# A change to a kernel

A Trainium2 kernel in Tile. Each change is traced through the code before it is run; then its result is given, and at the end why.

## The inputs

From the reference program:

~~~python
D_MODEL = 1024
BATCH = 1
SEQ = 256
DEPTH = 1
MEM_LEN = 256
D_CONV = D_MODEL
CONV_KERNEL = 31
D_SHORT = D_MODEL
SHORT_KERNEL = 3
D_POOL = D_MODEL
POOL_WINDOWS = (2, 4, 8, 16)
N_POOL_GROUPS = 4
POOL_GROUP = D_POOL // N_POOL_GROUPS
N_BRANCHES = 3
D_IN_PROJ = 2 * D_CONV + 3 * D_SHORT + D_POOL + N_BRANCHES * D_MODEL
N_XHEADS = 4
XHEAD_DIM = D_MODEL // N_XHEADS
N_EXPERTS = 32
TOP_K = 4
D_EXPERT = D_MODEL
SWIGLU_LIMIT = 7.0
SWIGLU_ALPHA = 1.702
EXPERT_BLOCK = 128
DEEPNORM_ALPHA = float((2 * DEPTH) ** 0.25)
DEEPNORM_BETA = float((8 * DEPTH) ** -0.25)
LN_EPS = 1e-5
DEPTH_2 = 2
HEAD_DIM = 64
N_SB_HEADS = 8
N_MOBA_HEADS = 8
N_ATT_HEADS = N_SB_HEADS + N_MOBA_HEADS
ATT_W = N_ATT_HEADS * HEAD_DIM
SB_QBLOCK = 128
MOBA_BLOCK = 256
MOBA_TOPK = 3
MOBA_QBLOCK = 32
N_RET_HEADS = 4
RET_DK = D_MODEL // N_RET_HEADS
RET_DV = 2 * RET_DK
RET_QK_W = N_RET_HEADS * RET_DK
RET_V_W = N_RET_HEADS * RET_DV
RET_CHUNK = 128
D_FF = -(-8 * D_MODEL // 768) * 256
def setup_inputs(seed=0):
    out = dict(first_inputs(seed))
    for name, value in second_inputs(seed + 1).items():
        if name != "x":
            out[name + "_2"] = value
    return out
def setup_inputs(seed=0):
    import zlib
    import numpy as np
    out = dict(_drawn_inputs(seed))
    spreads = {}
    factors = {'mem_ln_g': 4.962,
     'mem_ln_b': 2.891,
     'ln_a_b': 4.214,
     'b_a_out': 3.791,
     'b_gu': 8.0,
     'b_down': 8.0,
     'ret_gn_2': 2.883}
    for name, (base, spread) in spreads.items():
        noise = np.random.default_rng([zlib.crc32(name.encode()), seed]).standard_normal(out[name].shape)
        drawn = base * np.exp(spread * noise) if base else spread * noise
        out[name] = __import__('jax').numpy.asarray(drawn.astype(out[name].dtype))
    for name, factor in factors.items():
        out[name] = (out[name] * factor).astype(out[name].dtype)
    return out
~~~

## The kernel

This version passes the check below. Parts that the changes do not touch are left out, as marked.

~~~python
import math
from collections import deque
from contextlib import ExitStack
import numpy as np
import concourse.bass as bass
import concourse.tile as tile
from concourse import mybir
from concourse._compat import with_exitstack
F32 = mybir.dt.float32
F32R = mybir.dt.float32r
I32 = mybir.dt.int32
AF = mybir.ActivationFunctionType
ALU = mybir.AluOpType
AX = mybir.AxisListType
PSUM = bass.MemoryType.PSUM
D = 1024
T = 256
NCH = 8
NE = 32
CAP = 64
DFF = 2816
NFF = DFF // 128
ALPHA = float(2.0 ** 0.25)
# ... lines 24 to 35 left out
TP = 7
# ... lines 37 to 46 left out
RB = 5
SCR = 256
PAT = (None, 'A', None, 'D', 'B', None, None, 'C', None)
# ... lines 50 to 58 left out
VECS = [
    ("mem_ln_g", 8), ("mem_ln_b", 8), ("b_in", 72), ("conv_a_w", 31 * 8), ("conv_a_b", 8),
    ("ln_a_g", 8), ("ln_a_b", 8), ("b_a_out", 8), ("conv_b_w", 24), ("pool_scale", 8),
    ("ln1_g", 8), ("ln1_b", 8), ("ln2_g", 8), ("ln2_b", 8), ("ln3_g", 8), ("ln3_b", 8),
# ... lines 63 to 73 left out
def _pack(slices):
# ... lines 75 to 77 left out
    a = np.stack(slices).reshape(-1, 16, 128, 256)
    return np.ascontiguousarray(a.transpose(0, 2, 1, 3)), n
def _blk(j):
    return slice(j * 256, (j + 1) * 256)
def _moba_cols():
# ... lines 83 to 88 left out
    return np.array(idx)
def host_layout(inp):
    A = {k: np.asarray(v) for k, v in inp.items()}
    r = {}
    def feat(v):
        return np.ascontiguousarray(v.T.reshape(NCH, 128, T).transpose(1, 0, 2))
    r["xT"] = feat(A["x"][0])
    r["memT"] = feat(A["mem"][0])
    cols = np.empty((128, NCOL), np.float32)
    for n, w in VECS:
        v = A[n]
        if n == "conv_a_w":
            c = v[0].reshape(31, 8, 128).transpose(2, 1, 0).reshape(128, 248)
        elif n == "conv_b_w":
            c = v[0].reshape(3, 8, 128).transpose(2, 1, 0).reshape(128, 24)
        else:
            c = v.reshape(w, 128).T
# ... lines 106 to 108 left out
    sec = {"a1": 0, "a2": 1, "gb": 2, "gc": 3, "v": 4, "pool": 5, "ga": 6, "gb_": 7, "gc_": 8}
    def wi(s, j):
        return _slices(win, slice(sec[s] * 1024 + j * 256, sec[s] * 1024 + j * 256 + 256))
# ... lines 112 to 116 left out
    for j in range(4):
        sl += wi("gc", j) + wi("v", j) + wi("gb", j)
    for g in range(4):
        sl += _slices(A["pool_w"][0, g], slice(0, 256))
# ... lines 121 to 129 left out
    r["wpre"], _ = _pack(sl)
    ada = A["ada_w_2"].transpose(1, 0, 2).reshape(1024, 12288)
    r["wadb"] = np.ascontiguousarray(ada.T.reshape(24, 4, 128, 1024).transpose(0, 2, 1, 3))
    r["cb"] = np.ascontiguousarray(np.broadcast_to(A["c_2"], (128, 1024)))
# ... lines 134 to 140 left out
    for rows in ((slice(512, 1024), slice(0, 512)) if FIRST else (slice(0, 512), slice(512, 1024))):
        for j in range(4):
            sl += _slices(A["att_w_o_2"][0][rows], _blk(j))
    def ffn(l):
        s = []
        gu = A["ffn_w_gate_up_2"][l]
        for j in range(11):
            s += _slices(gu, _blk(j)) + _slices(gu, _blk(11 + j))
        for j in range(4):
            s += _slices(A["ffn_w_down_2"][l], _blk(j))
        return s
    sl += ffn(0)
    ri = A["ret_w_in_2"][0]
    for h in range(4):
        for j in range(2):
            sl += _slices(ri, _blk(16 + 2 * h + j))
        sl += _slices(ri, _blk(h)) + _slices(ri, _blk(4 + h))
        for j in range(2):
            sl += _slices(ri, _blk(8 + 2 * h + j))
    for rows in (slice(0, 1536), slice(1536, 2048)):
        for j in range(4):
            sl += _slices(A["ret_w_o_2"][0][rows], _blk(j))
    sl += ffn(1)
# ... lines 164 to 171 stand in the diff
    later = -(k[:, None] > k[None, :]).astype(np.float32)
    earlier = (k[:, None] < k[None, :]).astype(np.float32)
    io = np.broadcast_to(np.arange(128, dtype=np.float32), (128, 128))
    r["cst4"] = np.ascontiguousarray(np.concatenate([earlier, io], axis=1))
    cst = [np.eye(128, dtype=np.float32)]
    ci = np.empty((4, 16), np.float32)
    for g, w in enumerate((2, 4, 8, 16)):
        ci[g] = 1.0 / np.minimum(np.arange(16) + 1, w)
    cst.append(np.broadcast_to(ci.reshape(1, 64), (128, 64)))
    r["cst"] = np.ascontiguousarray(np.concatenate(cst, axis=1).astype(np.float32))
    pos = np.arange(T, dtype=np.float32)
    k = np.arange(128)
    q = np.arange(128)
    def tables(dim, rows):
        inv = (np.float32(10000.0) ** (-np.arange(0, dim, 2, dtype=np.float32) / np.float32(dim))).astype(np.float32)
        ang = (pos[:, None] * inv[None, :]).astype(np.float32)
        c, s = np.cos(ang).T, np.sin(ang).T
        rep = rows // c.shape[0]
        return np.tile(c, (rep, 1)), np.tile(s, (rep, 1))
    cm, sm = tables(64, 128)
    cr, sr = tables(256, 128)
    caus = np.where(k[:, None] >= q[None, :], 0.0, NEG)
    strict = (k[:, None] < q[None, :])
    parts = [cm, sm, caus, 0.0 * caus, caus, strict, later]
    r["cst2"] = np.ascontiguousarray(np.concatenate([p.astype(np.float32) for p in parts], axis=1))
    r["cst3"] = np.ascontiguousarray(np.concatenate([cr, sr], axis=1).astype(np.float32))
    parts = []
    for h in range(4):
        lg = np.log1p(-(2.0 ** (-5.0 - h)))
        d = q[None, :] - k[:, None]
        d0 = np.where(d >= 0, np.exp(lg * np.maximum(d, 0)), 0.0)
        d1 = np.exp(lg * (d + 128))
        parts += [d0 / 16.0, d1 / 16.0]
    r["dec"] = np.ascontiguousarray(np.concatenate([p.astype(np.float32) for p in parts], axis=1))
    return {n: np.ascontiguousarray(v) for n, v in r.items()}
INS = ["xT", "memT", "cols", "wpre", "wadb", "cb", "wpost", "rw", "rb", "wgu", "wdn", "bgu", "bdn", "cst", "cst2", "cst3", "cst4", "dec"]
class Weights:
    GR = 4
    def __init__(self, B, dram, share):
        self.B, self.dram, self.share = B, dram, share
# ... lines 212 to 214 left out
        self.raw = {}
# ... lines 216 to 218 left out
    def load(self, g, parts=None):
        if parts is None and (g in self.raw or g >= self.dram.shape[0]):
            return
        if g not in self.raw:
            self.raw[g] = self.B.raw.tile([128, 16, 256], F32, tag="raw", name="wraw")
        n = 4 if g == 0 else 1
        for i in parts or range(n):
            w = slice(16 * i // n, 16 * (i + 1) // n)
            self.B.nc.sync.dma_start(self.raw[g][:, w], self.dram[g][:, w])
    def split(self, eng=None):
# ... lines 229 to 231 left out
        src = self.raw[g][:, s:s + self.GR, :]
# ... lines 233 to 239 left out
        self.ins = (nc.scalar.activation(wh, src, AF.Copy).ins,
                    (eng or nc.vector).tensor_tensor(wl, src, wh.bitcast(F32), op=ALU.subtract).ins)
        self.ready.append((wh, wl))
        self.j += self.GR
        if s + self.GR == 16:
            del self.raw[g]
# ... lines 246 to 259 left out
def program(ctx: ExitStack, tc: tile.TileContext, A, out, stop=None):
    nc = tc.nc
    B = Block()
    B.nc = nc
    B.tc = tc
    V, S, G, PE = nc.vector, nc.scalar, nc.gpsimd, nc.tensor
    cp = ctx.enter_context(tc.tile_pool(name="cp", bufs=1))
    B.raw = ctx.enter_context(tc.tile_pool(name="raw", bufs=RB))
    tp = ctx.enter_context(tc.tile_pool(name="tp", bufs=TP))
    ps = ctx.enter_context(tc.tile_pool(name="ps", bufs=4, space=PSUM))
    def tmp(shape=(128, 256), tag="t", dt=F32, bufs=None):
        return tp.tile(list(shape), dt, tag=tag, name="tmp_" + tag, bufs=bufs)
    def psum(shape, tag="mm", bufs=None):
        return ps.tile(list(shape), F32, tag=tag, name="ps_" + tag, bufs=bufs)
# ... lines 274 to 282 left out
    G.memset(mean, 1.0 / D)
# ... lines 284 to 289 left out
    ident, cinv = part(128), part(64)
    def col(name, c, w=1):
        return cols[:, COL[name] + c:COL[name] + c + w]
    S.activation(tmp((128, 1), tag="junk", bufs=2), eps5, AF.Sigmoid)
# ... lines 294 to 305 left out
    def pump(n):
        if not bg:
            return
        with paced() if pace[0] else ExitStack():
            for _ in range(min(n, len(bg))):
# ... lines 311 to 313 left out
    class Part:
        def __init__(self, st, XH, XL, width):
            self.st, self.XH, self.XL, self.width = st, XH, XL, width
            self.pts = [psum([128, width]) for _ in range(2)]
            self.k = 0
        def run(self, n):
            for k in range(self.k, self.k + n):
                wh, wl = self.st.next()
                for m in range(2):
                    w = slice(m * 128, m * 128 + 128)
# ... lines 324 to 327 left out
    def product(st, XH, XL, kcs, evac, taps=0, width=T, mid={}, rest=None, ahead=0):
        spare[0]()
        pts = [psum([128, width]) for _ in range(2)]
        n = len(kcs)
        with ExitStack() as es:
            for i, kc in enumerate(kcs):
# ... lines 334 to 336 left out
                for m in range(2):
                    w = slice(m * 128, m * 128 + 128)
# ... lines 339 to 353 left out
    def product_tok(st, XH, XL, kcs, evac, taps=0):
        spare[0]()
        pts = [psum([128, 256]) for _ in range(2)]
        n = len(kcs)
        for i, kc in enumerate(kcs):
            wh, wl = st.next()
            for t in range(2):
                x = slice(t * 128, t * 128 + 128)
# ... lines 362 to 375 left out
    def scaled(H, L, c, x, g):
        i = S.activation(H[:, c, :T], x, AF.Copy, scale=g)
# ... lines 378 to 383 left out
    def split(dst_h, dst_l, src):
        return (S.activation(dst_h, src, AF.Copy).ins,
                V.tensor_tensor(dst_l, src, dst_h.bitcast(F32), op=ALU.subtract).ins)
# ... lines 387 to 391 left out
    def spread(dst, v, E):
        for t in range(2):
            d = tmp((128, 128))
            if E is S:
                i = S.activation(d, ident, AF.Copy, scale=v[:, t:t + 1])
            else:
                i = E.tensor_scalar(d, ident, v[:, t:t + 1], None, op0=ALU.mult)
            j = PE.matmul(dst[:, t * 128:t * 128 + 128], ones, d, start=True, stop=True)
        return j.ins
    class Stat:
        def __init__(self, center):
# ... lines 403 to 405 left out
            self.t = tp.tile([128, 2, T], F32, tag="stat", name="stat", bufs=2)
# ... lines 407 to 426 left out
        def sums(self):
# ... lines 428 to 430 left out
            for i in range(1 + self.center):
                for t in range(2):
                    w = slice(128 * t, 128 * t + 128)
                    xs = [self.t[:, i, w]] + [x[i][:, w] for x in self.late]
                    for n, x in enumerate(xs):
                        i_ = PE.matmul(e[:, i, t:t + 1], x, mean[:, 0:1], start=(n == 0), stop=(n == 2))
            return i_.ins
        def roots(self, eps):
# ... lines 439 to 441 left out
            if self.center:
# ... lines 443 to 446 left out
                S.activation(rs, rs, AF.Sqrt, bias=eps)
# ... lines 448 to 451 left out
            else:
                S.activation(rs, e[:, 0], AF.Sqrt, bias=eps)
# ... lines 454 to 458 left out
    line = []
    def normal(src, dst, H, L, c, nm, g, b, func=None):
        mu, rs = nm
        x = src[:, c, :]
# ... lines 463 to 470 left out
        if func is not None:
            y = tmp(tag="n", bufs=NB)
            S.activation(y, t, func, bias=b)
            line.append(split(H[:, c, :], L[:, c, :], y)[1])
            return
        if H is not None:
            S.activation(H[:, c, :], t, AF.Identity, bias=b)
            line.append(V.scalar_tensor_tensor(L[:, c, :], t, b, H[:, c, :].bitcast(F32), op0=ALU.add, op1=ALU.subtract).ins)
        if dst is not None:
            if H is None and c % 2:
                S.activation(dst[:, c, :], t, AF.Identity, bias=b)
# ... lines 482 to 491 left out
    def silu_c(pool, after=None):
        cb = pool.tile([128, D], F32, tag="cb", name="cb")
# ... lines 494 to 498 left out
    def vector_ada(n=1):
        for _ in range(n):
            if vec[0] is None:
                if not late:
                    return
                vec[:] = [B.raw.tile([128, 4, D], F32, tag="raw", name="wadb"), 0, late.popleft()]
# ... lines 505 to 507 left out
            with paced():
# ... lines 509 to 513 left out
                if i == 3:
                    V.tensor_tensor(ADA[:, k - 3:k + 1], ADA[:, k - 3:k + 1], col("ada_b_2", k - 3, 4), op=ALU.add)
# ... lines 516 to 519 left out
    rc = cp.tile([128, 2, NE], F32, name="rc")
# ... lines 521 to 525 left out
    def gain(n):
        l, i = divmod(n, 2)
        V.scalar_tensor_tensor(gain_[:, n], mod[:, l, 1 + 3 * i], 1.0, col("norm_gains_2", 8 * n, 8), op0=ALU.add, op1=ALU.mult)
    def norm_constants():
        g, b = col("ln3_g", 0, 8), col("ln3_b", 0, 8)
        G.memset(sc[:, :, 0], 1.0 / D)
        V.scalar_tensor_tensor(sc[:, :, 1], g, 1.0 / D, g, op0=ALU.mult, op1=ALU.mult)
        V.scalar_tensor_tensor(sc[:, :, 2], g, 1.0 / D, b, op0=ALU.mult, op1=ALU.mult)
        V.scalar_tensor_tensor(sc[:, :, 3], b, 1.0 / D, b, op0=ALU.mult, op1=ALU.mult)
        p = psum([128, NCH, 4], tag="tp", bufs=2)
        PE.matmul(p, ones, sc, start=True, stop=True)
# ... lines 537 to 541 left out
    def router_constants():
        rw = tmp((128, NCH, NE))
        nc.sync.dma_start(rw, A["rw"])
        nc.sync.dma_start(rc[:, 1], A["rb"])
        rwb = tmp((128, NCH, NE))
        G.memset(rwx[:, :, NE:], 1.0 / D)
        for k in range(NCH):
            G.tensor_scalar(rwx[:, k, :NE], rw[:, k], col("ln2_g", k), None, op0=ALU.mult)
            G.tensor_scalar(rwb[:, k], rw[:, k], col("ln2_b", k), None, op0=ALU.mult)
        p = psum([128, 2, NE], tag="tp", bufs=2)
        for k in range(NCH):
            PE.matmul(p[:, 0], ones, rwx[:, k, :NE], start=(k == 0), stop=(k == NCH - 1))
# ... lines 554 to 558 left out
    pre = mid.enter_context(tc.tile_pool(name="pre", bufs=1, reuse_waits="tile"))
    with tc.tile_pool(name="wp", bufs=3, reuse_waits="tile") as wp:
        B.wp = wp
# ... lines 562 to 567 left out
        cvap = pre.tile([128, NCH * (T + 288)], F32, tag="B", name="cvap")
# ... lines 569 to 571 left out
        for h in range(2):
            s = slice(4 * h, 4 * h + 4)
# ... lines 574 to 577 left out
        def conv_ops(c):
            acc = CV[:, c, :]
            def first():
                S.activation(acc, ap_[:, c, 2:2 + T], AF.Identity, bias=col("conv_a_b", c), scale=col("conv_a_w", c * 31))
            bg.append(first)
            side = []
            def other(k):
                w = ap_[:, c, 2 + k:2 + k + T]
                t = tmp(tag="n", bufs=NB)
                S.activation(t, w, AF.Copy, scale=col("conv_a_w", c * 31 + k))
# ... lines 588 to 591 left out
            def tap(k):
                V.scalar_tensor_tensor(acc, ap_[:, c, 2 + k:2 + k + T], col("conv_a_w", c * 31 + k), acc, op0=ALU.mult, op1=ALU.add)
# ... lines 594 to 598 left out
        for j in range(4):
            a1 = []
            product(wst, XH, XL, R8, lambda m, p: a1.append(p), taps=TAPS[0])
            def glu(m, p, j=j):
                c = 2 * j + m
                sg = tmp()
                S.activation(sg, p, AF.Sigmoid, bias=col("b_in", 8 + c))
                V.scalar_tensor_tensor(ap_[:, c, 32:32 + T], a1[m], col("b_in", c), sg, op0=ALU.add, op1=ALU.mult)
# ... lines 607 to 614 left out
        for j in range(4):
            def pool_in(m, p, j=j):
                S.activation(up[:, m, 16:], p, AF.Identity, bias=col("b_in", 40 + 2 * j + m))
            product(wst, XH, XL, R8, pool_in, taps=TAPS[1])
            src = up
            for i in range(j + 1):
                sh = 1 << i
                d = wa[i % 2]
                G.tensor_tensor(d[:, :, 16:], src[:, :, 16:], src[:, :, 16 - sh:272 - sh], op=ALU.add)
                src = d
            pd = tmp((128, 2, T), tag="pd", bufs=2)
            win = 2 << j
            V.scalar_tensor_tensor(pd, src[:, :, 16:], 1.0 / win, up[:, :, 16:], op0=ALU.mult, op1=ALU.subtract)
            hd = tmp((128, 2, 16), tag="hd", bufs=2)
            G.tensor_tensor(hd, src[:, :, 16:32], cinv[:, 16 * j:16 * j + 16].unsqueeze(1).to_broadcast([128, 2, 16]), op=ALU.mult)
            G.tensor_tensor(pd[:, :, 0:16], hd, up[:, :, 16:32], op=ALU.subtract)
            split(PH[:, 2 * j:2 * j + 2], PL[:, 2 * j:2 * j + 2], pd)
        YH, YL = pair("D", F32R)
# ... lines 633 to 635 left out
        for j in range(4):
            gcs = []
            def gate_c(m, p, j=j):
                t = tmp()
                S.activation(t, p, AF.Identity, bias=col("b_in", 24 + 2 * j + m))
# ... lines 641 to 643 left out
            def v_bc(m, p, j=j):
                c = 2 * j + m
                q = cvp[m]
                V.scalar_tensor_tensor(q[:, 2:], p, col("b_in", 32 + c), gcs[m], op0=ALU.add, op1=ALU.mult)
                u = tmp()
                S.activation(u, q[:, 0:T], AF.Copy, scale=col("conv_b_w", c * 3))
                for k in (1, 2):
                    V.scalar_tensor_tensor(u, q[:, k:k + T], col("conv_b_w", c * 3 + k), u, op0=ALU.mult, op1=ALU.add)
                us.append(u)
            product(wst, XH, XL, R8, v_bc, taps=TAPS[2])
            def gate_b(m, p, j=j):
                c = 2 * j + m
                y = tmp()
                V.scalar_tensor_tensor(y, p, col("b_in", 16 + c), us[m], op0=ALU.add, op1=ALU.mult)
# ... lines 658 to 660 left out
        for g in range(4):
            def pw(m, p, g=g):
                c = 2 * g + m
                S.activation(M[:, c, :], p, AF.Copy, scale=col("pool_scale", c))
            product(wst, PH, PL, [2 * g, 2 * g + 1], pw, taps=TAPS[3])
        for j in range(4):
            def gcm(m, p, j=j):
                c = 2 * j + m
                sg = tmp()
                S.activation(sg, p, AF.Sigmoid, bias=col("b_in", 64 + c))
                G.tensor_tensor(M[:, c, :], M[:, c, :], sg, op=ALU.mult)
            product(wst, XH, XL, R8, gcm, taps=TAPS[4])
        MT = B.raw.tile([128, NCH, T], F32, tag="raw", name="MT")
        nc.scalar.dma_start(MT, A["memT"])
        st = Stat(True)
        for c in range(NCH):
            st.add(MT[:, c, :])
        for j in range(4):
# ... lines 679 to 684 left out
            def yb(m, p, j=j):
# ... lines 686 to 694 left out
        SG, KT = pair("D")
# ... lines 696 to 741 left out
        L1 = pre.tile([128, NCH, T + 2], F32R, tag="A", name="L1")
        columns(H1, L1, col("ln1_g", 0, 8), col("ln1_b", 0, 8))
        QT = SG
        st = Stat(True)
# ... lines 746 to 761 left out
        def scores(h):
# ... lines 763 to 766 left out
            mx = tmp((128, 2), tag="mx")
# ... lines 768 to 770 left out
            sm = tmp((128, 2), tag="sm")
# ... lines 772 to 797 left out
        bgu, tri, iota = moec[:, 0:512], moec[:, 512:640], moec[:, 640:768]
# ... lines 799 to 802 left out
        held = []
# ... lines 804 to 829 left out
        x2t = single().rearrange("p (t a) n -> p t (a n)", t=2)
        lp = [psum([128, 33], tag="st", bufs=2) for _ in range(2)]
        ssq = tp.tile([128, T], F32, tag="sq", name="ssq", bufs=2)
        for j in range(4):
# ... lines 834 to 861 left out
            with tc.issue_after(es_ins) if j == 3 else ExitStack():
                p = psum([128, 2, 2, 128], tag="tp", bufs=2)
                for m in range(2):
                    for t in range(2):
                        PE.transpose(p[:, t, m], X0[:, 2 * j + m, t * 128:t * 128 + 128], ident)
                S.activation(x2t[:, :, 256 * j:256 * j + 256], p.rearrange("p t m n -> p t (m n)"), AF.Copy)
        nmu, sd = tmp((128, 2), tag="nmu", bufs=1), tmp((128, 2), tag="rsd", bufs=1)
        m2 = tmp((128, 2), tag="mx")
        for t in range(2):
            V.tensor_scalar(nmu[:, t:t + 1], lp[t][:, NE:], -1.0, None, op0=ALU.mult)
        V.tensor_tensor(m2, nmu, nmu, op=ALU.mult)
        V.tensor_tensor(m2, es, m2, op=ALU.subtract)
        S.activation(sd, m2, AF.Sqrt, bias=eps5)
        V.reciprocal(sd, sd)
        L = cp.tile([128, 2, NE], F32, name="L")
        for t in range(2):
            V.scalar_tensor_tensor(L[:, t], rc[:, 0], nmu[:, t:t + 1], lp[t][:, :NE], op0=ALU.mult, op1=ALU.add)
        for t in range(2):
            V.scalar_tensor_tensor(L[:, t], L[:, t], sd[:, t:t + 1], rc[:, 1], op0=ALU.mult, op1=ALU.add)
        nb = tmp((128, 2), tag="sm")
        V.tensor_tensor(nb, nmu, sd, op=ALU.mult)
        S.activation(x2t[:, 0], x2t[:, 0], AF.Identity, scale=sd[:, 0:1], bias=nb[:, 0:1])
        G.tensor_scalar(x2t[:, 1], x2t[:, 1], nmu[:, 1:2], sd[:, 1:2], op0=ALU.add, op1=ALU.mult)
    sums = {}
    def stats(c):
        if c == 0:
# ... lines 888 to 894 left out
            sums["u"] = broad(B.raw, "raw")
# ... lines 896 to 906 left out
    def begin(n):
        if not lead:
            w = B.raw.tile([128, 2, 8, 256], F32, tag="raw", name="wfirst").bitcast(F32R)
# ... lines 910 to 917 left out
    with tc.tile_pool(name="moe", bufs=1, reuse_waits="tile") as mo:
        experts(tc, A, B, pre, mo, tmp, psum, X0, (ident, tri, iota, ones, mean), Stat, normal, col, eps5, L, x2t, nmu, sd, bgu, es_ins, stats, spread, norm_constants, begin)
# ... lines 920 to 924 left out
    with tc.tile_pool(name="wp2", bufs=3, reuse_waits="tile") as wp, tc.tile_pool(name="post", bufs=1, reuse_waits="tile") as post:
        B.wp = wp
# ... lines 927 to 954 left out
        held = []
        def modulated(st, n):
# ... lines 957 to 963 left out
            def fix(p, y=None):
# ... lines 965 to 968 left out
                also[:] = [i, S.activation(y, t, AF.Identity, bias=a[:, 0:1]).ins]
# ... lines 970 to 981 left out
        def gated_add(n, XH, XL, kcs, part=False, taps=0):
# ... lines 983 to 985 left out
            if n < 3 and not part:
                U = st.U = broad(B.raw, "raw")
# ... lines 988 to 998 left out
        def rotary(pts, cos, sin, dst):
            a, b, d, e = (tmp() for _ in range(4))
# ... lines 1001 to 1006 left out
        def ffn(st, n):
            modulated(st, n)
            with tc.tile_pool(name="ffn", bufs=1, reuse_waits="tile") as fp:
# ... lines 1010 to 1028 left out
        V.tensor_copy(s5, sums["all"].rearrange("p t k -> p k t"))
# ... lines 1030 to 1032 left out
        u = [tmp((128, 2), tag="u", bufs=8) for _ in range(6)]
        V.tensor_scalar(nmu3, s1, -1.0, None, op0=ALU.mult)
        V.tensor_tensor(u[0], s1, s1, op=ALU.mult)
        V.tensor_tensor(u[1], s2, u[0], op=ALU.subtract)
        S.activation(u[1], u[1], AF.Sqrt, bias=eps5)
        V.tensor_tensor(u[2], s4, nmu3, op=ALU.mult)
        V.scalar_tensor_tensor(u[2], u[2], 2.0, s3, op0=ALU.mult, op1=ALU.add)
# ... lines 1040 to 1042 left out
        V.tensor_tensor(u[2], u[2], rs3, op=ALU.mult)
        V.scalar_tensor_tensor(u[2], u[3], 2.0, u[2], op0=ALU.mult, op1=ALU.add)
        V.tensor_tensor(u[4], u[2], rs3, op=ALU.mult)
        root = S.activation(u[4], u[4], AF.Sqrt, bias=kc[:, 3:4]).ins
        V.reciprocal(rm3, u[4])
        V.tensor_tensor(rr3, rm3, rs3, op=ALU.mult)
        nmb = tmp(tag="mu", bufs=1)
        nmc, rrc, rmc, rsc = (psum([128, T], tag=t, bufs=2) for t in ("tp", "st", "st", "tp"))
# ... lines 1051 to 1059 left out
        def fix3(p, y=None):
# ... lines 1061 to 1064 left out
            if F3:
                i = V.tensor_tensor(t, t, rrc, op=ALU.mult).ins
                w = tmp()
                j = S.activation(w, rmc, AF.Identity, scale=a[:, 1:2], bias=a[:, 2:3]).ins
# ... lines 1069 to 1073 left out
            also[:] = [i, S.activation(y, t, AF.Identity, bias=a[:, 2:3]).ins]
            return y
        def chain3():
            def h0(c):
# ... lines 1078 to 1080 left out
                w, v = (tmp(tag="n", bufs=NB) for _ in range(2))
                S.activation(w, rmc, AF.Identity, scale=k12[:, 1, c:c + 1], bias=mod[:, 0, 0, c:c + 1])
# ... lines 1083 to 1086 left out
            def back(c):
                x = X0[:, c, :]
                if BK:
                    G.tensor_tensor(x, x, rsb, op=ALU.mult)
                    S.activation(x, x, AF.Identity, scale=col("ln3_g", c), bias=col("ln3_b", c))
                else:
                    V.scalar_tensor_tensor(x, x, col("ln3_g", c), rsb, op0=ALU.mult, op1=ALU.mult)
                    G.tensor_scalar(x, x, col("ln3_b", c), None, op0=ALU.add)
# ... lines 1095 to 1115 left out
        with tc.tile_pool(name="att", bufs=1, reuse_waits="tile") as at:
            c2 = at.tile([128, A["cst2"].shape[1]], F32, name="cst2")
# ... lines 1118 to 1120 left out
            OH = at.tile([128, NCH, T], F32R, name="OH")
            OL = at.tile([128, NCH, T], F32R, name="OL")
            def wide(tag="e", bufs=4):
                return at.tile([128, 384], F32, tag=tag, bufs=bufs, name=tag)
# ... lines 1125 to 1136 left out
            strict2 = strict.unsqueeze(1).to_broadcast([128, 2, 128])
            qkv = {}
            for half in (1, 0):
                qkv[half] = [at.tile([128, 4, T], F32, tag=n, bufs=2, name=n) for n in ("KT", "QT")] + [at.tile([128, 2, 512], F32, tag="VT", bufs=2, name="VT")]
            def project(n, half, taps):
                KT, QT, VT = qkv[half]
                if n != "v":
                    dst = {"k": KT, "q": QT}[n]
                    for j in range(2):
                        into = None
                        if half == 0:
                            def ev(m, p, dst=dst, j=j):
                                S.activation(dst[:, 2 * j + m, :], p, AF.Copy, scale=0.125 if dst is QT else 1.0)
# ... lines 1150 to 1166 left out
            def sb_scores(h):
                c, x = divmod(h, 2)
                KT, QT, _ = qkv[0]
                row = slice(64 * x, 64 * x + 64)
                z = psum([128, 384], tag="tp", bufs=2)
                PE.matmul(z[:, 0:256], KT[row, c, 0:128], QT[row, c, :], start=True, stop=True)
                PE.matmul(z[:, 256:384], KT[row, c, 128:256], QT[row, c, 128:256], start=True, stop=True)
                az, sp = wide("az", AZ), tmp((128, 384), tag="pd", bufs=2)
                S.activation(az, z, AF.Abs)
                S.activation(az, az, AF.Exp, scale=-1.0)
                S.activation(az, az, AF.Ln, bias=1.0)
# ... lines 1178 to 1193 left out
            def mb_scores(h):
                g, r = divmod(h, 4)
                KT, QT, _ = qkv[1]
                row = slice(32 * r, 32 * r + 32)
                sp_ = psum([128, 384], tag="tp", bufs=2)
                for i in range(2):
                    PE.matmul(sp_[:, 0:128], QT[row, 2 * g + i, 0:128], KT[row, 2 * g + i, 0:128], start=(i == 0), stop=(i == 1))
                for i in range(2):
                    PE.matmul(sp_[:, 128:384], QT[row, 2 * g + i, 128:256], KT[row, 2 * g + i, :], start=(i == 0), stop=(i == 1))
                s = wide("az", AZ)
                mx = tmp((128, 2), tag="mx")
                sm = tmp((128, 2), tag="sm")
                for q in range(2):
                    w = slice(128 * q, 128 + 256 * q)
                    V.tensor_tensor_reduce(s[:, w], sp_[:, w], caus3[:, w], 0.125, 8.0 * NEG, op0=ALU.add, op1=ALU.max, accum_out=mx[:, q:q + 1])
                V.tensor_scalar(mx, mx, -1.0, None, op0=ALU.mult)
                for q in range(2):
                    w = slice(128 * q, 128 + 256 * q)
                    last_exp[0] = S.activation(s[:, w], s[:, w], AF.Exp, bias=mx[:, q:q + 1], accum_out=sm[:, q:q + 1])
                V.reciprocal(sm, sm)
                for q in range(2):
                    w = slice(128 * q, 128 + 256 * q)
                    G.tensor_scalar(s[:, w], s[:, w], sm[:, q:q + 1], None, op0=ALU.mult)
                state[h] = s
            def mb_turn(h):
                s = state.pop(h)
                pT = psum([128, 384], tag="st", bufs=2)
                for b in range(3):
                    PE.transpose(pT[:, 128 * b:128 * b + 128], s[:, 128 * b:128 * b + 128], ident)
# ... lines 1223 to 1254 left out
        st = ffn(st, 1)
# ... lines 1256 to 1258 left out
        with tc.tile_pool(name="ret", bufs=1, reuse_waits="tile") as rt:
# ... lines 1260 to 1264 left out
            def retain(h, QR, KR, vt, sg):
# ... lines 1266 to 1271 left out
                def inner():
                    ip = psum([128, 384], tag="tp", bufs=2)
# ... lines 1274 to 1279 left out
                def outer(t):
                    p = psum([128, 512], tag="tp", bufs=2)
# ... lines 1282 to 1288 left out
                    if t == 1:
                        sd = tmp((128, 2), tag="sm")
                        S.activation(sd, mv[:, :, 1], AF.Sqrt, bias=eps5)
                        V.reciprocal(sd, sd)
                        for i in range(2):
                            on[i] = tmp((128, 512), tag="pd", bufs=2)
                            V.tensor_scalar(on[i], got[i], mv[:, i, 0:1], sd[:, i:i + 1], op0=ALU.subtract, op1=ALU.mult)
                def turn(i2):
                    p = psum([128, 2, T], tag="st", bufs=2)
                    for m in range(2):
                        for t in range(2):
                            f = (2 * i2 + m) * 128
                            PE.transpose(p[:, m, 128 * t:128 * t + 128], on[t][:, f:f + 128], ident)
                    for m in range(2):
                        i = 2 * i2 + m
                        x = tmp()
                        V.scalar_tensor_tensor(x, p[:, m, :], col("ret_gn_2", 4 * h + i), sg[:, i, :], op0=ALU.mult, op1=ALU.mult)
                        split(OH[:, 4 * h + i, :], OL[:, 4 * h + i, :], x)
                bg.extend([inner, lambda: outer(0), lambda: outer(1), lambda: turn(0), lambda: turn(1)])
# ... lines 1308 to 1334 left out
        st = ffn(st, 3)
        nm = st.finish(eps6)
        for c in range(NCH):
            y = tmp()
            V.scalar_tensor_tensor(y, X0[:, c, :], col("final_norm_2", c), nm[1], op0=ALU.mult, op1=ALU.mult)
            nc.sync.dma_start(out[:, c, :], y)
def experts(tc, A, B, pre, mo, tmp, psum, X0, consts, Stat, normal, col, eps5, L, x2t, nmu, sd, bgu, es_ins, stats, spread, norm_constants, begin):
    nc = tc.nc
    V, S, G, PE = nc.vector, nc.scalar, nc.gpsimd, nc.tensor
    ident, tri, iota, ones, mean = consts
    def small(shape, name, dt=F32):
        return mo.tile(list(shape), dt, name=name)
    raws = {}
    turn_raw = [0, 0]
    once = ExitStack()
    head = once.enter_context(tc.tile_pool(name="head", bufs=1, reuse_waits="tile"))
    def raw(shape, name):
        if turn_raw[0] == KH:
            turn_raw[0] += 1
            turn_raw[1] = 1
            return head.tile(shape, F32, name=name)
        tag = PAT[(turn_raw[0] - turn_raw[1]) % len(PAT)]
        turn_raw[0] += 1
        if tag:
            return pre.tile(shape, F32, tag=tag, name=name)
        return B.raw.tile(shape, F32, tag="raw", name=name)
    def load(i):
# ... lines 1362 to 1381 stand in the diff
    def biased(i, banks, js=range(4)):
        for j in js:
            banks.append(psum([128, 512]))
            for x in range(2):
                o = 4 * (2 * i + x) + j
                PE.matmul(banks[j][row[x]], ident[:, o:o + 1].to_broadcast([128, CAP]), bgu, start=True, stop=False)
        return banks
    first_banks = []
    with tc.issue_after(es_ins):
        biased(0, first_banks, range(3))
    m8 = small([128, 2, 8], "m8")
    gt = small([128, 2, NE], "gt")
    eq = small([128, 2, NE], "eq")
    rank = small([128, 2, NE], "rank")
    cnt = small([128, 2], "cnt")
    need = small([128, 2], "need")
    nmx = small([128, 2], "nmx")
    ex = small([128, 2, NE], "ex")
    for t in range(2):
        V.max(m8[:, t, :], L[:, t, :])
    fourth = m8[:, :, 3:4].to_broadcast([128, 2, NE])
    V.tensor_tensor(eq, L, fourth, op=ALU.is_equal)
    V.tensor_tensor(gt, L, fourth, op=ALU.is_gt)
    V.tensor_scalar(nmx, m8[:, :, 0], -1.0, None, op0=ALU.mult)
    for t in range(2):
        S.activation(ex[:, t, :], L[:, t, :], AF.Exp, bias=nmx[:, t:t + 1])
    V.tensor_reduce(cnt, gt, axis=AX.X, op=ALU.add)
    V.tensor_scalar(need, cnt, -1.0, float(4), op0=ALU.mult, op1=ALU.add)
    for t in range(2):
        V.tensor_tensor_scan(rank[:, t, :], ones[:, :NE], eq[:, t, :], 0.0, op0=ALU.mult, op1=ALU.add)
    mask = small([128, 2, NE], "mask")
    for t in range(2):
        V.scalar_tensor_tensor(mask[:, t, :], rank[:, t, :], need[:, t:t + 1], eq[:, t, :], op0=ALU.is_le, op1=ALU.mult)
    V.tensor_tensor(mask, mask, gt, op=ALU.add)
    pp = psum([128, 3, NE], tag="tp", bufs=2)
# ... lines 1417 to 1423 left out
    posm = small([128, 2, NE], "posm")
    V.scalar_tensor_tensor(posm, pp[:, 0:2, :], 1.0, mask, op0=ALU.add, op1=ALU.mult)
    pos_ins = V.tensor_scalar(posm, posm, -1.0, None, op0=ALU.add).ins
    gates = small([128, 2, NE], "gates")
    sm = small([128, 2], "sm")
    with tc.issue_after(pos_ins):
        V.tensor_tensor(ex, ex, mask, op=ALU.mult)
    V.tensor_reduce(sm, ex, axis=AX.X, op=ALU.add)
    V.reciprocal(sm, sm)
    for t in range(2):
        V.tensor_scalar(gates[:, t, :], ex[:, t, :], sm[:, t:t + 1], None, op0=ALU.mult)
    def gather(i, then=None):
        e = slice(2 * i, 2 * i + 2)
        St, GS = (tmp((128, 2, 2, CAP)) for _ in range(2))
        for t in range(2):
            with tc.issue_after(pos_ins):
                V.tensor_tensor(St[:, t], iota[:, :CAP].unsqueeze(1).to_broadcast([128, 2, CAP]),
                            posm[:, t, e].unsqueeze(2).to_broadcast([128, 2, CAP]), op=ALU.is_equal)
            G.tensor_tensor(GS[:, t], St[:, t], gates[:, t, e].unsqueeze(2).to_broadcast([128, 2, CAP]), op=ALU.mult)
        xs = mo.tile([128, NCH, 2 * CAP], F32, tag="xs", name="xs")
        for h in range(2):
            p = psum([128, 4, 2 * CAP], tag="tp", bufs=2)
            with tc.issue_after(then(xs)) if h and then else ExitStack():
                for k in range(4):
                    f = (4 * h + k) * 128
                    for t in range(2):
                        PE.matmul(p[:, k, :], x2t[:, t, f:f + 128], St[:, t].rearrange("p e s -> p (e s)"), start=(t == 0), stop=(t == 1))
            for k in range(4):
                f = 4 * h + k
                if k % 2:
                    V.tensor_scalar(xs[:, f, :], p[:, k, :], col("ln2_g", f), col("ln2_b", f), op0=ALU.mult, op1=ALU.add)
                else:
                    S.activation(xs[:, f, :], p[:, k, :], AF.Identity, scale=col("ln2_g", f), bias=col("ln2_b", f))
        return xs, GS
    def gate_up(banks, xs, r, ks):
        for k in ks:
            for j in range(4):
                for x in range(2):
                    i_ = PE.matmul(banks[j][row[x]], xs[:, k, row[x]], r["g", k][:, x, 512 * j:512 * j + 512], start=False, stop=(k == NCH - 1))
        return i_.ins
    oh = {0: gather(0, lambda xs: gate_up(first_banks, xs, raws[0], range(2)))}
# ... lines 1465 to 1469 left out
    def residual():
# ... lines 1471 to 1475 left out
        for c in range(NCH):
            normal(X0, X0, None, None, c, (mu, b[:, 1]), col("ln2_g", c), col("ln2_b", c))
    def biases(bdn):
        gT = mo.tile([NE, T], F32, name="gT")
        p = psum([128, T], tag="tp", bufs=2)
        for t in range(2):
            PE.transpose(p[:NE, t * 128:t * 128 + 128], gates[:, t, :], ident)
        V.tensor_copy(gT, p[:NE, :])
        for c in range(NCH):
            p = psum([128, T], tag="tp", bufs=2)
            PE.matmul(p, bdn[:, c * 128:c * 128 + 128], gT, start=True, stop=True)
            V.scalar_tensor_tensor(acc[:, c, :], X0[:, c, :], ALPHA, p, op0=ALU.mult, op1=ALU.add)
    def swiglu(banks, act):
        for h in range(2):
            g, s, u = (tmp((128, 512), tag=t, bufs=b) for t, b in (("pd", 2), ("stat", 2), ("pd2", 1)))
            V.tensor_scalar(g, banks[h], 7.0, None, op0=ALU.min)
            S.activation(s, g, AF.Sigmoid, scale=1.702)
            V.tensor_scalar(u, banks[2 + h], 7.0, -7.0, op0=ALU.min, op1=ALU.max)
            G.tensor_tensor(g, g, s, op=ALU.mult)
            V.scalar_tensor_tensor(act[:, 512 * h:512 * h + 512], u, 1.0, g, op0=ALU.add, op1=ALU.mult)
    def turn(act, actT):
        for q in range(2):
            p = psum([128, 4, 128], tag="tp", bufs=2)
            for i in range(4):
                k = 4 * q + i
                PE.transpose(p[:, i, :], act[:, k * 128:k * 128 + 128], ident)
            V.tensor_copy(actT[:, 4 * q:4 * q + 4, :], p)
    def combine(Y, GST, cs=range(4), done=None):
        for c in cs:
            p = psum([128, 2, T], tag="tp", bufs=2)
            for m in range(2):
                PE.matmul(p[:, m, :], Y[:, (2 * c + m) * 128:(2 * c + m) * 128 + 128], GST, start=True, stop=True)
            V.tensor_tensor(acc[:, 2 * c:2 * c + 2, :], acc[:, 2 * c:2 * c + 2, :], p, op=ALU.add)
            if done:
# ... lines 1510 to 1563 stand in the diff
        load(i)
        r = raws.pop(i)
        xs, GS = oh.pop(i)
        banks = first_banks if i == 0 else biased(i, [])
        gate_up(banks, xs, r, range(0 if i else 2, NCH))
        if i == 0:
            once.close()
            work = es.enter_context(tc.tile_pool(name="work", bufs=1, reuse_waits="tile"))
        act = work.tile([128, D], F32, tag="act", name="act")
        swiglu(banks, act)
        if i == 0:
            bdn = work.tile([NE, D], F32, tag="Y", name="bdn")
            nc.scalar.dma_start(bdn, A["bdn"])
            oh[1] = gather(1)
        if i == 1:
            biases(bdn)
            norm_constants()
        if prev is not None:
            combine(*prev)
        if i == 3:
            load(i + 1)
            rv = nc.values_load(mosti[0:1, 0:1], min_val=0, max_val=T)
            with tc.If(rv > CAP):
                overflow(work)
        if 0 < i < NE // 2 - 1:
            oh[i + 1] = gather(i + 1)
        gst = psum([128, T], tag="tp", bufs=2)
        for t in range(2):
            PE.transpose(gst[:, t * 128:t * 128 + 128], GS[:, t].rearrange("p e s -> p (e s)"), ident)
        GST = tmp()
        V.tensor_copy(GST, gst)
        actT = work.tile([128, NCH, 128], F32, tag="actT", name="actT")
        turn(act, actT)
        if i == 0:
            residual()
        yb = [psum([128, 512], tag="st", bufs=2) for _ in range(2)]
        Y = work.tile([128, D], F32, tag="Y", name="Y")
        last_pair = i == NE // 2 - 1
# ... lines 1602 to 1608 stand in the diff
                    for c in range(4) if SK == 7 else range(4 * (k - SK) // (8 - SK), 4 * (k - SK + 1) // (8 - SK)):
                        stats(c)
            S.activation(Y[:, 512 * j:512 * j + 256], yb[j][:, :256], AF.Copy)
            V.tensor_copy(Y[:, 512 * j + 256:512 * j + 512], yb[j][:, 256:])
        if last_pair:
            begin(BG[0])
            combine(Y, GST, range(2, 3), stats)
            begin(BG[1])
            combine(Y, GST, range(3, 4), stats)
            begin(BG[2])
        prev = (Y, GST)
    es.close()
def kernel(**inputs):
    import concourse.bacc as bacc
    from concourse.bass_utils import run_bass_kernel_spmd
    arrays = host_layout(inputs)
    nc = bacc.Bacc("TRN2", target_bir_lowering=False, num_devices=1, dynamic_dma_scratch_size=SCR)
    aps = {n: nc.dram_tensor(f"in_{n}", arrays[n].shape, F32, kind="ExternalInput").ap() for n in INS}
    out = nc.dram_tensor("out_y", (128, NCH, T), F32, kind="ExternalOutput").ap()
    with tile.TileContext(nc, schedule_with_timeline_sim=True) as tc:
        program(tc, aps, out)
    r = run_bass_kernel_spmd(nc, [{f"in_{n}": arrays[n] for n in INS}], core_ids=[0])
    y = np.asarray(r.results[0]["out_y"])
    return np.ascontiguousarray(y.transpose(1, 0, 2).reshape(1, D, T).transpose(0, 2, 1))
~~~

## The check

Each version is built for the chip and then run in the instruction-level simulator with its race detector on. The run must end, and the outputs must be finite and agree with the reference within bounds. A version can fail by a data race, a semaphore race, a deadlock, NaN or inf, wrong values, a read of memory that it has not written, or a refusal by the build. The simulator fills memory that was never written with NaN and refuses most reads of bytes that still belong to an earlier tile. Tile gives a tile its slot at its first write; tiles of one tag take their slots in the order in which the code first writes them, while other ready work may be reordered; a deadlock over slots is found when the kernel is built.

## Change 1, to the kernel above

~~~diff
--- before.py
+++ after.py
@@ -164,8 +164,8 @@
     r["wpost"], _ = _pack(sl)
     r["rw"] = np.ascontiguousarray(A["router_w"][0].reshape(8, 128, NE).transpose(1, 0, 2))
     r["rb"] = np.ascontiguousarray(np.broadcast_to(A["router_b"][0][None], (128, NE)))
-    r["wgu"] = A["w_gu"][0]
-    r["wdn"] = A["w_down"][0]
+    r["wgu"] = np.ascontiguousarray(A["w_gu"][0].reshape(NE // 2, 2, NCH, 128, 2 * D).transpose(0, 2, 3, 1, 4))
+    r["wdn"] = np.ascontiguousarray(A["w_down"][0].reshape(NE // 2, 2, 2, 4, 128, 2, 512).transpose(0, 5, 2, 4, 3, 1, 6))
     r["bgu"] = np.ascontiguousarray(A["b_gu"][0].reshape(NE * 4, 512))
     r["bdn"] = np.ascontiguousarray(A["b_down"][0])
     k = np.arange(128)
@@ -1362,20 +1362,17 @@
         if i in raws or i >= NE // 2:
             return
         r = {}
-        e = slice(2 * i, 2 * i + 2)
         for k in range(NCH):
             r["g", k] = raw([128, 2, 2 * D], "wgu")
-            nc.sync.dma_start(r["g", k], A["wgu"][e, 128 * k:128 * k + 128].rearrange("x p n -> p x n"))
+            nc.sync.dma_start(r["g", k], A["wgu"][i, k])
         for j in range(2):
             for h in range(2):
-                r["d", j, h] = raw([128, 2, 4, 512], "wdn")
+                r["d", j, h] = raw([128, 4, 2, 512], "wdn")
                 if 2 * i + h < 2 * WD or not j:
-                    for x in range(2):
-                        nc.sync.dma_start(r["d", j, h][:, x], A["wdn"][2 * i + x, 512 * h:512 * h + 512, 512 * j:512 * j + 512].rearrange("(k p) n -> p k n", p=128))
+                    nc.sync.dma_start(r["d", j, h], A["wdn"][i, j, h])
                 else:
                     for k in range(4):
-                        o = 512 * h + 128 * k
-                        nc.sync.dma_start(r["d", j, h][:, :, k], A["wdn"][e, o:o + 128, 512 * j:512 * j + 512].rearrange("x p n -> p x n"))
+                        nc.sync.dma_start(r["d", j, h][:, k], A["wdn"][i, j, h, :, k])
         raws[i] = r
     load(0)
     row = [slice(64 * x, 64 * x + 64) for x in range(2)]
@@ -1510,54 +1507,57 @@
                 done(2 * c)
                 done(2 * c + 1)
     def overflow(work):
-        with tc.For_i(0, NE, 1) as e:
-            pc, gc = tmp((128, 2, 1), tag="mx"), tmp((128, 2, 1), tag="sm")
-            V.tensor_copy(pc, posm[:, :, bass.ds(e, 1)])
-            V.tensor_copy(gc, gates[:, :, bass.ds(e, 1)])
-            bt = work.tile([4, 512], F32, tag="bo", name="bo")
-            nc.sync.dma_start(bt, A["bgu"].rearrange("(e j) n -> e j n", j=4)[bass.ds(e, 1)].rearrange("e j n -> (e j) n"))
-            xo = mo.tile([128, D], F32, tag="xs", name="xo")
-            act = work.tile([128, D], F32, tag="Y", name="acto")
-            at = work.tile([128, D], F32, tag="actT", name="ato")
-            actT = at.rearrange("p (k s) -> p k s", k=NCH)
-            def piece(src):
-                w = tmp((128, 512), tag="pd", bufs=2)
-                nc.sync.dma_start(w, src.rearrange("e p n -> (e p) n"))
-                return w
-            for r in range(2):
-                pr = tmp((128, 2, 1), tag="mx")
-                V.tensor_scalar(pr, pc, float(-(CAP + 128 * r)), None, op0=ALU.add)
-                So, Go = tmp((128, 2, 128)), tmp((128, 2, 128))
+        with tc.For_i(0, NE // 2, 1) as e:
+            for x in range(2):
+                overflow_of(work, e, x)
+    def overflow_of(work, e, x):
+        pc, gc = tmp((128, 2, 1), tag="mx"), tmp((128, 2, 1), tag="sm")
+        V.tensor_copy(pc, posm.rearrange("p t (i x) -> p t i x", x=2)[:, :, bass.ds(e, 1), x])
+        V.tensor_copy(gc, gates.rearrange("p t (i x) -> p t i x", x=2)[:, :, bass.ds(e, 1), x])
+        bt = work.tile([4, 512], F32, tag="bo", name="bo")
+        nc.sync.dma_start(bt, A["bgu"].rearrange("(e x j) n -> e x j n", x=2, j=4)[bass.ds(e, 1), x].rearrange("e j n -> (e j) n"))
+        xo = mo.tile([128, D], F32, tag="xs", name="xo")
+        act = work.tile([128, D], F32, tag="Y", name="acto")
+        at = work.tile([128, D], F32, tag="actT", name="ato")
+        actT = at.rearrange("p (k s) -> p k s", k=NCH)
+        def piece(src):
+            w = tmp((128, 512), tag="pd", bufs=2)
+            nc.sync.dma_start(w, src.rearrange("e p n -> (e p) n"))
+            return w
+        for r in range(2):
+            pr = tmp((128, 2, 1), tag="mx")
+            V.tensor_scalar(pr, pc, float(-(CAP + 128 * r)), None, op0=ALU.add)
+            So, Go = tmp((128, 2, 128)), tmp((128, 2, 128))
+            for t in range(2):
+                V.tensor_scalar(So[:, t, :], iota, pr[:, t, :], None, op0=ALU.is_equal)
+                V.tensor_scalar(Go[:, t, :], So[:, t, :], gc[:, t, :], None, op0=ALU.mult)
+            for k in range(NCH):
+                p = psum([128, 128], tag="tp", bufs=2)
                 for t in range(2):
-                    V.tensor_scalar(So[:, t, :], iota, pr[:, t, :], None, op0=ALU.is_equal)
-                    V.tensor_scalar(Go[:, t, :], So[:, t, :], gc[:, t, :], None, op0=ALU.mult)
-                for k in range(NCH):
-                    p = psum([128, 128], tag="tp", bufs=2)
-                    for t in range(2):
-                        PE.matmul(p, x2t[:, t, k * 128:k * 128 + 128], So[:, t, :], start=(t == 0), stop=(t == 1))
-                    S.activation(xo[:, k * 128:k * 128 + 128], p, AF.Identity, scale=col("ln2_g", k), bias=col("ln2_b", k))
-                gst = psum([128, T], tag="tp", bufs=2)
-                for t in range(2):
-                    PE.transpose(gst[:, t * 128:t * 128 + 128], Go[:, t, :], ident)
-                GST = tmp()
-                V.tensor_copy(GST, gst)
-                banks = [psum([128, 512]) for _ in range(4)]
+                    PE.matmul(p, x2t[:, t, k * 128:k * 128 + 128], So[:, t, :], start=(t == 0), stop=(t == 1))
+                S.activation(xo[:, k * 128:k * 128 + 128], p, AF.Identity, scale=col("ln2_g", k), bias=col("ln2_b", k))
+            gst = psum([128, T], tag="tp", bufs=2)
+            for t in range(2):
+                PE.transpose(gst[:, t * 128:t * 128 + 128], Go[:, t, :], ident)
+            GST = tmp()
+            V.tensor_copy(GST, gst)
+            banks = [psum([128, 512]) for _ in range(4)]
+            for j in range(4):
+                PE.matmul(banks[j], ident[0:4, j:j + 1].to_broadcast([4, 128]), bt, start=True, stop=False)
+            for k in range(NCH):
                 for j in range(4):
-                    PE.matmul(banks[j], ident[0:4, j:j + 1].to_broadcast([4, 128]), bt, start=True, stop=False)
-                for k in range(NCH):
-                    for j in range(4):
-                        w = piece(A["wgu"][bass.ds(e, 1), k * 128:k * 128 + 128, 512 * j:512 * j + 512])
-                        PE.matmul(banks[j], xo[:, k * 128:k * 128 + 128], w, start=False, stop=(k == NCH - 1))
-                swiglu(banks, act)
-                turn(act, actT)
-                yb = [psum([128, 512], tag="st", bufs=2) for _ in range(2)]
-                for k in range(NCH):
-                    for j in range(2):
-                        w = piece(A["wdn"][bass.ds(e, 1), k * 128:k * 128 + 128, 512 * j:512 * j + 512])
-                        PE.matmul(yb[j], actT[:, k, :], w, start=(k == 0), stop=(k == NCH - 1))
+                    w = piece(A["wgu"][bass.ds(e, 1), k, :, x, 512 * j:512 * j + 512])
+                    PE.matmul(banks[j], xo[:, k * 128:k * 128 + 128], w, start=False, stop=(k == NCH - 1))
+            swiglu(banks, act)
+            turn(act, actT)
+            yb = [psum([128, 512], tag="st", bufs=2) for _ in range(2)]
+            for k in range(NCH):
                 for j in range(2):
-                    V.tensor_copy(act[:, 512 * j:512 * j + 512], yb[j])
-                combine(act, GST)
+                    w = piece(A["wdn"][bass.ds(e, 1), j, k // 4, :, k % 4, x, :])
+                    PE.matmul(yb[j], actT[:, k, :], w, start=(k == 0), stop=(k == NCH - 1))
+            for j in range(2):
+                V.tensor_copy(act[:, 512 * j:512 * j + 512], yb[j])
+            combine(act, GST)
     es = ExitStack()
     prev = None
     for i in range(NE // 2):
@@ -1602,7 +1602,7 @@
         for j in range(2):
             for k in range(NCH):
                 for x in range(2):
-                    PE.matmul(yb[j][row[x]], actT[:, k, row[x]], r["d", j, k // 4][:, x, k % 4, :], start=(k == 0), stop=(k == NCH - 1))
+                    PE.matmul(yb[j][row[x]], actT[:, k, row[x]], r["d", j, k // 4][:, k % 4, x, :], start=(k == 0), stop=(k == NCH - 1))
                 if last_pair and j and k == 3:
                     combine(Y, GST, range(2))
                 if last_pair and j and k >= SK:
~~~

### Trace

1. Diff, hunk by hunk.
 - Host: `wgu` becomes a 5-D array and `wdn` a 7-D array; element counts are unchanged.
 - `load`: `e` is removed. Each `r["g", k]` is filled from `A["wgu"][i, k]`. The `r["d", j, h]` tile goes from `[128, 2, 4, 512]` to `[128, 4, 2, 512]`, with one DMA where there were two, or four per-`k` DMAs in the other branch.
 - `overflow`: the loop of 32 trips becomes 16 trips with a Python loop over `x`. The body moves to `overflow_of(work, e, x)` with new indices into `posm`, `gates`, `bgu`, `wgu` and `wdn`. Tags touched: mx, sm, t, pd, bo, xs, Y, actT; PSUM tags tp, mm, st.
 - Down matmul: the moving operand is indexed `[:, k % 4, x, :]`.

2. `wgu` on the host. The source is (32, 1024, 2048), as the old slices `[e, 128 * k:..]` with `2 * D` columns imply. The reshape gives (16, 2, 8, 128, 2048) = (i, x, k, p, n), and transpose (0, 2, 3, 1, 4) gives (i, k, p, x, n). `A["wgu"][i, k]` is therefore [128, 2, 2048], and element (p, x, n) is expert 2i+x, row 128k+p. The old rearrange "x p n -> p x n" named the same element. At i=0, k=0 this covers rows 0..127 of experts 0 and 1; at i=15, k=7 it covers rows 896..1023 of experts 30 and 31. `gate_up` still reads `[:, x, 512 * j:..]`, so its meaning is kept.

3. `wdn` on the host. The reshape (16, 2, 2, 4, 128, 2, 512) is (i, x, h, k, p, j, n): row = 512h + 128k + p, column = 512j + n. Transpose (0, 5, 2, 4, 3, 1, 6) picks i, j, h, p, k, x, n. `A["wdn"][i, j, h]` is [128, 4, 2, 512], exactly the new tile shape. The branch by `k` uses `A["wdn"][i, j, h, :, k]`, which is [128, 2, 512], into `[:, k]`, also [128, 2, 512]. All four k are written, so no part of the tile is left unwritten.

4. Reader of that tile. Does the product index match? `r["d", j, k // 4][:, k % 4, x, :]`: for k=5, x=1 it takes h=1, k'=1, rows 512+128+p = 640+p, and `actT[:, 5, row[1]]` is the activation for features 640..767. k=0 gives rows 0..127 and k=7 gives 896..1023. The operand is [128, 512], unit step, one PSUM bank of output. The two hunks changed together; leaving one old would have swapped x and k, but none is left in the printed lines.

5. Size and slot of the load tiles. 4·2·512·4 B = 16 KiB per partition, the same as before, for tag raw, for the tags A to D in `pre`, and for `head`. `raw()` is called once per tile in the same order, so `PAT` and `KH` meet the same turns. Replacing two DMAs by one leaves one first write to wait for the slot, and every matmul that reads any half now depends on that one DMA. No explicit wait is removed, since Tile forms them from tile accesses. The 16 KiB run per partition has the form of `wraw`, [128, 16, 256] F32, already loaded this way. The descriptor count stays far under the 65,535 per engine that the Trainium skill's DMA page gives as the limit.

6. Removed name `e` in `load`: its uses were the two rearranged slices, both replaced. The hunk prints the function through `raws[i] = r` and no reader remains. `overflow_of` is defined before the expert loop calls `overflow`, and closes over `posm`, `gates`, `x2t`, `iota`, `combine`. Its local `e` and `x` are parameters.

7. Indices in the overflow. `posm` is [128, 2, 32]; "p t (i x) -> p t i x" gives [128, 2, 16, 2]; `[:, :, bass.ds(e, 1), x]` gives [128, 2, 1], offset 2e+x. At e=0, x=0 it is expert 0; e=7, x=1 gives 15; e=15, x=1 gives 31, in bounds. `pc` is [128, 2, 1], equal. `gates` is the same. Both were written before the first pair.

8. `bt`: bgu (128, 512) becomes (16, 2, 4, 512); `[ds(e, 1), x]` is [1, 4, 512], rows 8e+4x.. = 4(2e+x).., correct. Question: can "(e j) n" merge e with j when e's step is 4096 elements and 4·512 is 2048? Before, those steps agreed. The e count is 1, and the old `piece(A["wgu"][bass.ds(e, 1), k * 128:..., ...])` merged an e step of 2,097,152 with p spanning 128·2048 = 262,144, also unequal, in a version that passed. So a dim of count 1 merges regardless of its step.

9. `piece` sources. `[ds(e, 1), k, :, x, 512 * j:..]` on (i, k, p, x, n) is [1, 128, 512]; `[ds(e, 1), j, k // 4, :, k % 4, x, :]` on (i, j, h, p, k, x, n) is [1, 128, 512] too. Both become [128, 512], the shape of `w`. For k=6, j=1: h=1, k'=2, row 512+256+p = 768+p, paired with `actT[:, 6, :]`. Right. The largest offset is 15·4,194,304 elements plus the rest, the same array size as before.

10. Slots in the doubled body. mx takes `pc`, `pr`, `pr` per x: six per trip against TP = 7. sm takes two. Tag t takes So, Go, GST per r, rotating as the two r passes already did. Tags bo, xs, Y, actT have one slot each, so at x=1 they are allocated again: `bt` waits for the bias matmul of x=0, r=1; `xo` for its last gate matmul; `acto` for `combine`; `ato` for its last down matmul. Could a cycle form? Each of these last readers comes earlier in code than the new first write and needs nothing from x=1. pd's two slots serve `swiglu`'s `g` and the pieces in the same alternation as across r. No cycle follows. Before the loop, `combine(*prev)` has read the old Y, and `xs` of pair 3 was consumed by `gate_up`; the pair's live `act` has its own tag.

11. mm holds four banks, st two, tp two; the x=1 pass follows x=0 just as r=1 follows r=0, and each group begins with `start=True`. `acc` is updated by V through `combine`, expert by expert in the old order, so the sums are the same.

12. Forecast. The riskiest new accesses are the dynamic slice mixed with integer indices on rearranged or 7-D arrays, and the `bt` merge. The count-1 merge in the old `piece` closes the latter; the shapes in steps 7 and 9 agree for the former. The remaining doubt is builder behaviour over the doubled loop body. No fault was found on the printed lines, so a pass is expected.

Verdict before the run: it passes the check (chance of passing: 90 in 100).

### Result

The version deadlocked.

~~~text
DeadlockException: Deadlock detected!
Tile wgu_6398 (needed by I-6399, InstDMACopy from kernel.py::1367) is waiting for a slot of tag 'C' of pool 'pre' (bufs=1); all of that tag's slots are held by wdn_6271.
Tile wdn_6404 (needed by I-6405, InstDMACopy from kernel.py::1372) is waiting for a slot of tag 'A' of pool 'pre' (bufs=1); all of that tag's slots are held by wdn_6277.
Tile wdn_6408 (needed by I-6409, InstDMACopy from kernel.py::1372) is waiting for a slot of tag 'D' of pool 'pre' (bufs=1); all of that tag's slots are held by wgu_6390.
Tile wdn_6410 (needed by I-6411, InstDMACopy from kernel.py::1372) is waiting for a slot of tag 'B' of pool 'pre' (bufs=1); all of that tag's slots are held by wgu_6392.
Tile wgu_6400 (needed by I-6401, InstDMACopy from kernel.py::1367) is waiting for a slot of tag 'raw' of pool 'raw' (bufs=5); all of that tag's slots are held by wdn_6273, wdn_6275, wgu_6388, wgu_6394, wgu_6396.
Tile tmp_t_6450 (needed by I-6426, BassTileConditionalBlock from kernel.py::1586) is waiting for a slot of tag 't' of pool 'tp' (bufs=7); only 1 of that tag's slots is held (by tmp_t_6166), but this control-flow block can't start until as many are free as its body uses.
If the tiles on a line above must be live at the same time, raise bufs= for their tag or give some of them another tag.
  line 1628, in kernel: with tile.TileContext(nc, schedule_with_timeline_sim=True) as tc:
~~~

## Trying a fix

The last line of the message is the root: the `tc.If` block at line 1586 needs tag `t` of pool `tp`, 7 slots, and `tmp_t_6166` holds one. That tile is likely pair 3's `GS`, whose transposes follow the block. The block starts only when as many slots are free as its body uses. The old body made `So`, `Go`, `GST` for two `r`: six tiles against six free slots. The change's `for x in range(2)` doubles that to twelve, so all seven slots are wanted and the block never starts. The down matmuls behind it never release the `wdn` and `wgu` tiles, hence the other lines. Step 10 relied on rotation and missed the reservation. With one slot of tag `t` held and `bufs=7`, the body must again use at most six; hoisting the three tiles above `r` does so and keeps the paired loop and packed weights. Tag `mx` makes six, within seven.

~~~diff
--- before.py
+++ after.py
@@ -1525,8 +1525,8 @@
             nc.sync.dma_start(w, src.rearrange("e p n -> (e p) n"))
             return w
+        So, Go, GST = tmp((128, 2, 128)), tmp((128, 2, 128)), tmp()
         for r in range(2):
             pr = tmp((128, 2, 1), tag="mx")
             V.tensor_scalar(pr, pc, float(-(CAP + 128 * r)), None, op0=ALU.add)
-            So, Go = tmp((128, 2, 128)), tmp((128, 2, 128))
             for t in range(2):
                 V.tensor_scalar(So[:, t, :], iota, pr[:, t, :], None, op0=ALU.is_equal)
@@ -1540,5 +1540,4 @@
             for t in range(2):
                 PE.transpose(gst[:, t * 128:t * 128 + 128], Go[:, t, :], ident)
-            GST = tmp()
             V.tensor_copy(GST, gst)
             banks = [psum([128, 512]) for _ in range(4)]
~~~

Three `t` tiles per `x` make six per trip, the old count, and six are free beside the one held. At `r` = 1 the tiles are rewritten; Tile makes each write wait for the matmuls, transposes and `combine` of `r` = 0, all earlier in code, so no cycle forms. No space is added. What remains is `mx`, now six of seven if nothing else holds two, and a fault in the doubled loop body that the deadlock hid. Chance of passing: 87 in 100.

The patched version passed the check.

The run confirms that six tiles of tag t per trip fit the block, and that mx at six does no harm; the patched version was not run on a chip. The patch cures the fault. It gives up the overlap between the two `r` passes that separate `So`, `Go` and `GST` tiles allowed. One reading is off: "The down matmuls behind it never release the `wdn` and `wgu` tiles". The held `wgu` tiles are pair 4's, and gate matmuls read those.

## Why change 1 failed

A block's need per tag is the number of tiles that its traced body takes, capped at `bufs`. The reservation comes from the message; the cap follows from the starting kernel, whose body took 100 tiles of tag pd with `bufs=2` and passed. Before the change, `For_i(0, NE, 1)` traced one expert, whose tiles just fitted beside the one live across the block.

On a chip. The build stops while the instructions are being ordered, so no program exists and nothing reaches a chip.

The trace in hindsight. Step 10 failed: "Tag t takes So, Go, GST per r, rotating as the two r passes already did." It counted mx at six against 7 but never counted t in the same way.

`TP = 7`, the three `tmp` calls per `r`, and `GS` read after `with tc.If(rv > CAP)` were all printed, so the shortage could be found by reading, given that a block must find the slots of its body free before it starts. Step 10's list of tiles live over the block checked `xs`, the old Y and `act` but left out `GS`. Its "No cycle follows" was therefore false. Step 1's list of tags touched leaves out `stat` and `pd2`, which `swiglu` takes in the body; the message names neither.

The layout and index findings of steps 2 to 4 and 7 hold, and the patched version keeps those lines unchanged.

To carry over. When a change enlarges the body of a Tile `If` or loop, count per tag all tiles the traced body uses, Python unrolling included, cap the count at `bufs`, and compare it with `bufs` minus the tiles of that tag that are written before the block, not used in it and read after it.
